# A change to a kernel

A Trainium2 kernel in raw Bass. Each change is traced through the code before it is run; then its result is given, and at the end why.

## The inputs

From the reference program:

~~~python
D_MODEL = 1024
BATCH = 1
SEQ = 256
DEPTH = 2
GRID_W = 64
CTX_LEN = 256
HEAD_DIM = 64
ATTN_WIDTH = D_MODEL // 2
N_Q_HEADS = ATTN_WIDTH // HEAD_DIM
N_KV_HEADS = N_Q_HEADS // 4
GQA_GROUP = N_Q_HEADS // N_KV_HEADS
KV_WIDTH = N_KV_HEADS * HEAD_DIM
POOL_WINDOWS = (2, 4, 8, 16)
N_POOL_GROUPS = len(POOL_WINDOWS)
POOL_WIDTH = D_MODEL // 4
POOL_GROUP = POOL_WIDTH // N_POOL_GROUPS
N_FOURIER_GROUPS = 4
FOURIER_WIDTH = D_MODEL // 4
FOURIER_GROUP = FOURIER_WIDTH // N_FOURIER_GROUPS
MIX_WIDTH = ATTN_WIDTH + POOL_WIDTH + FOURIER_WIDTH
Q_END = ATTN_WIDTH
K_END = Q_END + KV_WIDTH
KV_END = K_END + KV_WIDTH
POOL_END = KV_END + POOL_WIDTH
IN_WIDTH = POOL_END + FOURIER_WIDTH
D_FF = -(-8 * D_MODEL // (3 * 256)) * 256
Q_BLOCK = 128
ROPE_THETA = 10000.0
EPS = 1e-6
DEPTH_2 = 1
D_MIX = D_MODEL
D_ATT = D_MIX // 2
ATT_HEAD_DIM = 64
ATT_HEADS = D_ATT // ATT_HEAD_DIM
D_MLSTM = D_MIX - D_ATT
MLSTM_HEADS = 4
MLSTM_HEAD_DIM = D_MLSTM // MLSTM_HEADS
def setup_inputs(seed=0):
    out = dict(first_inputs(seed))
    for name, value in second_inputs(seed + 1).items():
        if name != "x":
            out[name + "_2"] = value
    return out
def setup_inputs(seed=0):
    import zlib
    import numpy as np
    out = dict(_drawn_inputs(seed))
    spreads = {}
    factors = {'b_ada': 2.732,
     'g_mix': 4.772,
     'g_ffn': 2.847,
     'q_gain': 8.0,
     'k_gain': 8.0,
     'pool_scale': 6.508,
     'b_ada_2': 3.596,
     'norm1_g_2': 8.0,
     'conv_b_2': 64.0,
     'attn_out_g_2': 8.0,
     'mlstm_out_g_2': 8.0,
     'norm2_g_2': 8.0,
     'b_rg_2': 8.0,
     'b_re_2': 34.337,
     'norm_f_g_2': 8.755}
    for name, (base, spread) in spreads.items():
        noise = np.random.default_rng([zlib.crc32(name.encode()), seed]).standard_normal(out[name].shape)
        drawn = base * np.exp(spread * noise) if base else spread * noise
        out[name] = jnp.asarray(drawn.astype(out[name].dtype))
    for name, factor in factors.items():
        out[name] = (out[name] * factor).astype(out[name].dtype)
    return out
~~~

## The kernel

This version passes the check below. Parts that the changes do not touch are left out, as marked.

~~~python
import numpy as np
import concourse.bass as bass
from concourse import mybir
F32 = mybir.dt.float32
F32R = mybir.dt.float32r
BF16 = mybir.dt.bfloat16
I32 = mybir.dt.int32
U32 = mybir.dt.uint32
ALU = mybir.AluOpType
ACT = mybir.ActivationFunctionType
AX = mybir.AxisListType
D = 1024
KT = 8
# ... lines 14 to 31 left out
def constants():
# ... lines 33 to 61 left out
    for w, win in enumerate((2, 4, 8, 16)):
# ... lines 63 to 104 left out
        self.slot, self.landed, self.fill, self.used, self.after = slot, landed, fill, None, None
# ... lines 106 to 117 left out
        load.after, self.inside[k] = self.inside[k], load
# ... lines 119 to 121 left out
    def __init__(self, parts, n, N, pair=None):
        self.parts, self.n, self.N, self.out, self.pair, self.bank, self.after = parts, n, N, None, pair, None, None
def fm(ap, k):
    return ap.rearrange("p (k n) -> p k n", k=k)
def block_program(nc, A):
    def sem(name):
        return nc.alloc_semaphore(name)
# ... lines 129 to 132 left out
    XT = at("XT", [128, KT, 512], F32, oX)
    HH = at("HH", [128, KT, 512], F32R, oH)
    HL = at("HL", [128, KT, 512], F32R, oH + 16 * KB)
# ... lines 136 to 143 left out
    TMP = [at(f"TMP{i}", [128, 512], F32, oZ + 2 * KB * i) for i in range(8)]
    RES = at("RES", [128, S_END], F32, oS)
    ONES = at("ONES", [128, 128], F32, oS + 3072)
# ... lines 147 to 152 left out
    SC = at("SC", [128, KT, 32], F32, oS + 8864)
# ... lines 154 to 156 left out
    HSQ = [at(f"HSQ{q}", [128, 512], F32, oG + 6 * KB + 2 * KB * q) for q in range(5)]
# ... lines 158 to 163 left out
    P1 = [at(f"P{i}", [128, 512], F32, o) for i, o in enumerate(
# ... lines 165 to 207 left out
    WR = at("WR", [128, 8, 36], F32, oZ + 16 * KB)
    RB = at("RB", [128, 36], F32, oZ + 16 * KB + 1152)
    RT = at("RT", [128, 1700], F32, oZ)
    INTS = at("INTS", [128, 32], I32, oZ + 6912)
    WS4 = at("WS4", [128, N_BLOCKS], F32, oZ + 7168)
    PW = at("PW", [128, 4, 128], F32, oZ + 8 * KB)
    QW2 = at("QW2", [128, 4, N_BLOCKS], F32, oZ + 10 * KB)
    DG = at("DG", [128, 4, 128], F32, oZ + 11 * KB)
    GSR = at("GSR", [128, 2, 256], F32, oZ + 14 * KB)
    H2T = at("H2T", [128, 2, 1024], F32, o2)
    G8T = at("G8T", [8, 128], F32, oG + 8 * KB)
    G2Q = at("G2Q", [128, 256], F32, oG + 9 * KB)
    NFB = at("NFB", [128, 1024], F32, oG + 10 * KB)
    XG = [at(f"XG{i}", [128, 8, 256], F32, oH + 8 * KB * i) for i in range(2)]
    SLOT = [at(f"SLOT{i}", [128, 2, 256], F32, oH + 16 * KB + 2 * KB * i) for i in range(2)]
    SB_T = [at(f"SBT{i}", [128, 256], F32, oH + 20 * KB + KB * i) for i in range(3)]
    U = [at(f"U{i}", [128, 256], F32, oH + 23 * KB + KB * i) for i in range(2)]
    SIL = at("SIL", [128, 4, 32], F32, oH + 25 * KB)
    HT = [at(f"HT{i}", [128, 4, 32], F32, oH + 26 * KB + 512 * i) for i in range(2)]
    Y = [at(f"Y{i}", [128, 256], F32, oH + 27 * KB + KB * i) for i in range(2)]
    ZERO = at("ZERO", [128, 512], BF16, o2 + 25792)
    SS = at("SS", [128, 2, 4], F32, oH + 29 * KB)
    RS = at("RS", [128, 2], F32, oH + 29 * KB + 64)
    JUNK = [at(f"JUNK{i}", [128, 256], F32, oH + KB * i) for i in range(8)]
    OUT = at("OUT", [128, 2, 1024], F32, oR + 24 * KB)
    PS = [nc.alloc_psum_tensor(f"ps{i}", [128, 512], F32) for i in range(8)]
    ident = RES[:, S_ID:S_BD]
    bd = RES[:, S_BD:S_COS]
    cos1, sin1 = RES[:, S_COS:S_SIN], RES[:, S_SIN:S_END]
    rb = TMP[7]
    V2 = 2
    d_ring = [sem(f"d_ring{k}") for k in range(SLOTS)]
    d_cs = sem("d_cs")
    d_res, d_vec, d_wp, d_two, d_wr, d_out = (sem(n) for n in ("d_res", "d_vec", "d_wp", "d_two", "d_wr", "d_out"))
    s_init, s_vt, s_xt, s_x0, s_sc = (sem(n) for n in ("s_init", "s_vt", "s_xt", "s_x0", "s_sc"))
    s_amm, s_at, s_atr, s_mod = (sem(n) for n in ("s_amm", "s_at", "s_atr", "s_mod"))
    s_sqa, s_sqd, s_sum, s_ln, s_rstd, s_sg, s_t, s_affa, s_affp, s_hh, s_hl = (
        sem(n) for n in ("s_sqa", "s_sqd", "s_sum", "s_ln", "s_rstd", "s_sg", "s_t", "s_affa", "s_affp", "s_hh", "s_hl"))
    s_wh, s_wl, s_mm, s_xr = (sem(n) for n in ("s_wh", "s_wl", "s_mm", "s_xr"))
    s_evi, s_ztr, s_z = (sem(n) for n in ("s_evi", "s_ztr", "s_z"))
    s_hsq, s_hnm, s_hln, s_hex, s_hnd, s_rp, s_rope = (
        sem(n) for n in ("s_hsq", "s_hnm", "s_hln", "s_hex", "s_hnd", "s_rp", "s_rope"))
    s_sco, s_max, s_ex, s_rcp, s_nrm, s_tn, s_pt, s_pv = (
        sem(n) for n in ("s_sco", "s_max", "s_ex", "s_rcp", "s_nrm", "s_tn", "s_pt", "s_pv"))
    s_ot, s_gh, s_gl, s_mx, s_dm = (sem(n) for n in ("s_ot", "s_gh", "s_gl", "s_mx", "s_dm"))
    s_silu, s_gu, s_fh, s_fl = (sem(n) for n in ("s_silu", "s_gu", "s_fh", "s_fl"))
    s_tab, s_cs, s_cv, s_cvs, s_gt, s_ao, s_m2h, s_m2l, s_mla, s_mld, s_mlp = (
        sem(n) for n in ("s_tab", "s_cs", "s_cv", "s_cvs", "s_gt", "s_ao", "s_m2h", "s_m2l", "s_mla", "s_mld", "s_mlp"))
# ... lines 256 to 262 stand in the diff
    s_ints, s_fsq, s_fr, s_fo, s_half = (sem(n) for n in ("s_ints", "s_fsq", "s_fr", "s_fo", "s_half"))
    ring = Ring(SLOTS)
    def token_load(name):
        return ring.plan(lambda e, k: e.dma_start(R[k][:, :].rearrange("p (a d) -> p a d", a=2),
                                                  A[name][0].rearrange("(a p) d -> p a d", p=128)).then_inc(d_ring[k], 16))
    def column_load(src, c0, n):
        v = src.rearrange("(k p) n -> p k n", p=128)
        return ring.plan(lambda e, k: e.dma_start(fm(R[k][:, 0:8 * n], 8), v[:, :, c0:c0 + n]).then_inc(d_ring[k], 16))
    def down_load(src, k0, kn, c0):
        v = src.rearrange("(k p) n -> p k n", p=128)
        return ring.plan(lambda e, k: e.dma_start(fm(R[k][:, 0:kn * 256], kn), v[:, k0:k0 + kn, c0:c0 + 256])
                         .then_inc(d_ring[k], 16))
    def pair_rows(src):
        return [src[256 * g:256 * g + 256].rearrange("(k p) n -> p k n", p=64) for g in range(2)]
    def out_load(src, c0):
        lo, hi = pair_rows(src)
        rest = src[512:1024].rearrange("(k p) n -> p k n", p=128)
        def fill(e, k):
            dst = fm(R[k][:, :], 8)
            e.dma_start(dst[0:64, 0:4, :], lo[:, :, c0:c0 + 256]).then_inc(d_ring[k], 16)
            e.dma_start(dst[64:128, 0:4, :], hi[:, :, c0:c0 + 256]).then_inc(d_ring[k], 16)
            e.dma_start(dst[:, 4:8, :], rest[:, :, c0:c0 + 256]).then_inc(d_ring[k], 16)
        return ring.plan(fill, parts=3)
    def const_load(name, n):
        return ring.plan(lambda e, k: e.dma_start(R[k][:, 0:n], A[name]).then_inc(d_ring[k], 16), hold=True)
    tiles, ada = [], []
    ada_src = [A["w_ada"][0], A["w_ada"][1], A["w_ada_2"][0]]
    def ada_load(src):
        return ring.plan(lambda e, k: e.dma_start(R[k][:, :], src).then_inc(d_ring[k], 16))
    def plan_ada(n):
        for a in range(len(ada), len(ada) + n):
            c, k = 2048 * (a // 8 % 3), a % 8
            load = ada_load(ada_src[a // 24][128 * k:128 * k + 128, c:c + 2048])
            load.used = (s_amm, a + 1)
            ada.append(load)
    def plan_tiles(src, cols, N, fill=0, each=8):
        for j, c in enumerate(cols):
            if c % 256 == 0 or each == 4:
                if each == 8:
                    load = column_load(src, c, 256)
            t = len(tiles)
            tiles.append(Tile([(load, 128 * (c // 128 % 2), 8)], 128, N[j] if isinstance(N, list) else N))
            load.used = (s_wl, t + 1)
            plan_ada(fill)
    def plan_queries(src, j, N):
        v = src.rearrange("(k p) n -> p k n", p=128)[:, :, 0:512].rearrange("p k (h c) -> p k h c", h=2)
        def fill(e, k):
            dst = R[k][:, :].rearrange("p (k h n) -> p k h n", k=8, h=2)
            for g in range(2):
# ... lines 312 to 322 left out
        N = 512 if i == 0 else 256
# ... lines 324 to 371 left out
    for j, (name, m) in enumerate(pieces):
# ... lines 373 to 406 left out
    for j, (name, m) in enumerate(pieces):
# ... lines 408 to 416 left out
    ROWS2 = {j: q for q, j in enumerate(j for j, (name, m) in enumerate(pieces) if name in ("va", "v"))}
    last_in = {}
    for t, tile in enumerate(tiles):
        j = t - first_of["in2"]
        tile.bank = t % 4 if j < 0 else j if j < 4 else (j - 4) % 3 if j < N_IN2 else (j - N_IN2) % 4
        tile.after = last_in.get(tile.bank)
# ... lines 423 to 447 left out
    def dve_start(e):
        e.memset(ONES[:, :], 1.0).then_inc(s_init, 1)
# ... lines 450 to 453 left out
        for k in range(KT):
# ... lines 455 to 468 left out
    def pe_start(e):
        e.wait_ge(d_res, 16)
        for k in range(KT):
# ... lines 472 to 485 left out
    def pool_mixer_weights(e, layer):
# ... lines 487 to 493 left out
        for k, name in enumerate(("w_pool", "w_four")):
            for g in range(4):
                h = 64 * (g % 2)
                e.dma_start(WPF[h:h + 64, 2 * k + g // 2, h:h + 64], A[name][layer, g]).then_inc(d_wp, 16)
    def pe_ada(e, a):
        load, k = ada[a], a % 8
        e.wait_ge(d_ring[load.slot], load.landed)
        if a == 0:
            e.wait_ge(s_sc, 1)
        elif k == 0:
            e.wait_ge(s_at, a // 8)
        for g in range(4):
            last = e.matmul(PS[6][32 * g:32 * g + 32, :], SC[:, k, :], R[load.slot][:, 512 * g:512 * g + 512], start=(k == 0),
                            stop=(k == 7))
        last.then_inc(s_amm, 1)
    def act_ada(e, b):
        e.wait_ge(s_amm, 8 * b + 8)
        if b:
            e.wait_ge(s_atr, b)
        if b == 6:
            e.wait_ge(s_mm, first_of["in", 1])
        elif b == 5:
            e.wait_ge(s_mm, first_of["gu", 0, 0] + 4)
        e.activation((AT8 if b == 8 else AT)[:, :], PS[6][:, :], ACT.Copy).then_inc(s_at, 1)
    def pe_ada_turn(e, b):
        e.wait_ge(s_at, b + 1)
        if b:
            e.wait_ge(s_mod, b)
            e.wait_ge(s_z, 1 if b == 1 else 5 if b < 6 else 10)
        else:
            e.wait_ge(s_init, 6)
        for j in range(4):
            last = e.transpose(PS[7][:, 128 * j:128 * j + 128], (AT8 if b == 8 else AT)[:, 128 * j:128 * j + 128], ident)
        last.then_inc(s_atr, 1)
    def dve_ada(e, b):
        which, c = b // 3, 16 * (b % 3)
        col = (V_BADA + 48 * which if which < 2 else V_BADA2) + c
        mod = MOD[:, which, c:c + 16, :].rearrange("p (g j) r -> p g j r", g=4)
        bias = VEC[:, col:col + 16].rearrange("p (g j) -> p g j", g=4).unsqueeze(3).to_broadcast([128, 4, 4, 3])
        e.wait_ge(s_atr, b + 1)
        e.tensor_tensor(mod, PS[7][:, :].rearrange("p (j g r) -> p g j r", j=4, g=4)[:, :, :, 0:3], bias, ALU.add).then_inc(s_mod, 1)
    def turned_at(a):
        return a // 8 - 1 if a % 8 == 1 and a not in (9, 49, 65) else None
    def pe_fill(e, a):
        if a < N_ADA:
            pe_ada(e, a)
            if turned_at(a) is not None:
                pe_ada_turn(e, turned_at(a))
    def act_fill(e, a):
        if a < N_ADA and a % 8 == 7:
            act_ada(e, a // 8)
    def dve_fill(e, a):
# ... lines 546 to 552 stand in the diff
        return (s_sqd, 4 * n - 2 + k // 2 + 1) if k % 2 else (s_sqa, 4 * n + 2 + k // 2 + 1)
# ... lines 554 to 576 stand in the diff
    def act_norm(e, n, N, pooled, cols, shift, dst=None):
        e.wait_ge(s_sg, n + 1)
        for k in range(KT):
            if n == 0 and k == 1:
                act_split(e, 1)
            e.wait_ge(s_t, 8 * n + k + 1)
            t = TMP[k % 7]
            to = t if dst is None else dst[:, k, :]
            e.activation(to[:, 0:cols], t[:, 0:cols], ACT.Identity, bias=shift(k), scale=SG[:, k, 0:1]).then_inc(s_affa, 1)
            if dst is None:
                e.wait_ge(s_affa, 8 * n + k + 1)
                if pooled:
                    e.wait_ge(s_affp, 8 * n + k + 1)
                e.activation(HH[:, k, 0:N], t[:, 0:N], ACT.Copy).then_inc(s_hh, 1)
    def pool_norm(e, n, shift):
        e.wait_ge(s_sg, n + 1)
        for k in range(0 if n else 1, KT):
            e.wait_ge(s_t, 8 * n + k + 1)
            if n == 0 and k == 1:
                e.wait_ge(s_affp, 1)
            t = TMP[k % 7][:, 256:512]
            e.tensor_scalar(t, t, SG[:, k, 1:2], shift(k), ALU.mult, ALU.add).then_inc(s_affp, 1)
    def dve_first_norm(e, scale):
        e.wait_ge(s_rstd, 1)
        for k in range(7):
            e.tensor_tensor(TMP[k][:, :], XT[:, k, :], rb[:, :], ALU.mult).then_inc(s_t, 1)
        dve_ada(e, 0)
        scale(e)
        e.wait_ge(s_sg, 1)
        e.wait_ge(s_t, 1)
        e.tensor_scalar(TMP[0][:, 256:512], TMP[0][:, 256:512], SG[:, 0, 1:2], MOD[:, 0, 0, 1:2], ALU.mult, ALU.add).then_inc(s_affp, 1)
        for k in range(KT):
            e.wait_ge(s_hh, k + 1)
            e.tensor_tensor(HL[:, k, :], TMP[k % 7][:, :], HH[:, k, :].bitcast(F32), ALU.subtract).then_inc(s_hl, 1)
            if k == 0:
                dve_high(e, 2)
                dve_high(e, 3)
                e.wait_ge(s_hl, 1)
                e.tensor_tensor(TMP[0][:, :], XT[:, 7, :], rb[:, :], ALU.mult).then_inc(s_t, 1)
    def dve_norm(e, n, N, scale, split=True, t0=None):
        scale(e)
        if t0 is not None:
            dve_high(e, t0 + 2)
            dve_high(e, t0 + 3)
        e.wait_ge(s_rstd, n + 1)
        for k in range(KT + 3):
            if k < KT:
                if k == 7:
                    e.wait_ge(*((s_hl, 8 * n + 1) if split else (s_affa, 8 * n + 1)))
                e.tensor_tensor(TMP[k % 7][:, 0:N], XT[:, k, 0:N], rb[:, 0:N], ALU.mult).then_inc(s_t, 1)
            if k >= 3 and split:
                j = k - 3
                e.wait_ge(s_hh, 8 * n + j + 1)
                e.tensor_tensor(HL[:, j, 0:N], TMP[j % 7][:, 0:N], HH[:, j, 0:N].bitcast(F32), ALU.subtract).then_inc(s_hl, 1)
# ... lines 631 to 652 left out
    def held(tag, load):
        return [at(f"{tag}{x}", [128, 8, 128], F32R, oR + 8 * KB * load.slot + 4 * KB * y) for y, x in enumerate("HL")]
    OUT2_ROOMS = [held("WQ", fourth)] + [[at(f"WO{j}{x}", [128, 8, 128], F32R, oH + 8 * KB * j + 4 * KB * y)
                                          for y, x in enumerate("HL")] for j in range(4)]
# ... lines 657 to 729 left out
        n, N = tile.n, tile.N
# ... lines 731 to 760 left out
                e.matmul(b[:, 0:N], room[t0 + j][0][:, k, :], xh(k, N), start=(k == 0), stop=False)
                e.matmul(b[:, 0:N], room[t0 + j][0][:, k, :], xl(k, N), start=False, stop=False)
        for j in range(4):
            b, N = bank_of(t0 + j), tiles[t0 + j].N
            e.wait_ge(s_wl, t0 + j + 1)
            for k in range(8):
                last = e.matmul(b[:, 0:N], room[t0 + j][1][:, k, :], xh(k, N), start=False, stop=(k == 7))
            last.then_inc(s_mm, 1)
    def pe_linear(e, t0, n, xh, xl, ready, after=None, mid=None):
        for j in range(n):
            if t0 not in fours:
                pe_tile(e, t0 + j, xh, xl, ready if j == 0 else None)
            elif j == 0:
                pe_four(e, t0, xh, xl, ready)
            elif j >= 4:
                pe_tile(e, t0 + j, xh, xl, None, None if mid is None else lambda: mid(j))
            if after is not None:
                after(j)
    def linear(split, e, t0, n, after=None, begun=0, then=None):
        for t in range(t0 + begun, t0 + 1):
            split(e, t)
        done = max(begun, 1)
        for j in range(n):
            ahead = j + 1 if t0 not in fours else j + 4 if j < 2 else j + 1
            if t0 == first_of["in2"]:
                ahead = j + 4 if j < 3 else j + 2
            elif t0 == t2:
                ahead = j + 4
            while done < min(ahead + 1, n):
                split(e, t0 + done)
                done += 1
            if j == n - 1 and then is not None:
                split(e, then)
            if j >= n - 2 and t0 == first_of["in2"]:
                split(e, t2 + j - n + 2)
            if after is not None:
                after(j)
    def act_linear(e, t0, n, after=None, begun=0, then=None):
        linear(act_split, e, t0, n, after, begun, then)
    def dve_linear(e, t0, n, after=None, begun=0, then=None):
        linear(dve_split, e, t0, n, after, begun, then)
    hh = lambda k, N: HH[:, k, 0:N]
    hl = lambda k, N: HL[:, k, 0:N]
    gh = lambda k, N: GH[:, k, 0:N]
    gl = lambda k, N: GL[:, k, 0:N]
    def dve_residual(e, t, key, i, j, gate, streams):
        e.wait_ge(s_mm, t + 1)
        for s in range(streams):
            sl = slice(256 * s, 256 * s + 256)
# ... lines 810 to 820 stand in the diff
    def act_in(e, i, j):
        t = first_of["in", i] + j
        N = tiles[t].N
        e.wait_ge(s_mm, t + 1)
        if j == 0:
            dst = KTr[:, 0:N]
        elif j in ROW_OF:
            z = ROW_OF[j]
            if z >= 3:
                e.wait_ge(s_ztr, 5 * i + z - 2)
            dst = ZT[z % 3][:, 0:N]
        else:
            dst = QT[:, j - 2, 0:N]
        e.activation(dst, bank_of(t)[:, 0:N], ACT.Copy).then_inc(s_evi, 1)
    def pe_rows(e, i, j):
        z, nt = ROW_OF[j], tiles[first_of["in", i] + j].N // 128
        e.wait_ge(s_evi, 10 * i + j + 1)
        e.wait_ge(s_mod, 6 if i else 1 if z == 0 else 2)
        if z:
            e.wait_ge(s_z, 5 * i + z)
        for a in range(nt):
            last = e.transpose(PS[7][:, 128 * a:128 * a + 128], ZT[z % 3][:, 128 * a:128 * a + 128], ident)
        last.then_inc(s_ztr, 1)
    def dve_rows(e, i, j):
        z, nt = ROW_OF[j], tiles[first_of["in", i] + j].N // 128
        e.wait_ge(s_ztr, 5 * i + z + 1)
        e.tensor_copy(Z[:, 0:nt, 128 * z:128 * z + 128], PS[7][:, 0:128 * nt].rearrange("p (a n) -> p a n", n=128))\
            .then_inc(s_z, 1)
    FILLS = {3: (8, 9, 10, 11), 4: (12, 13), 5: (14, 15), 6: (16, 17), 7: (18, 19), 8: (20, 21), 9: (22, 23)}
    def fills_of(i, j):
        return () if i else FILLS.get(j, ())
    def head_job(i, q):
        return (KTr[:, :], 512) if q == 0 else (QT[:, q - 1, 0:tiles[first_of["in", i] + 2].N], tiles[first_of["in", i] + 2].N)
    def act_head_square(e, i, q):
        src, n = head_job(i, q)
        e.wait_ge(s_evi, 10 * i + (q + 2 if q else 1))
        e.activation(HSQ[q][:, 0:n], src, ACT.Square).then_inc(s_hsq, 1)
    def pe_head_sums(e, i, queries):
        for q in range(1, 5) if queries else (0,):
            n = head_job(i, q)[1]
            out = PS[5][0:32, 0:n] if q == 0 else PS[4][32 * q - 32:32 * q, 0:n]
            e.wait_ge(s_hsq, 5 * i + q + 1)
            last = e.matmul(out, bd[:, 0:128:4], HSQ[q][:, 0:n], start=True, stop=True)
        last.then_inc(s_hnm, 1)
    def act_head_root(e, i, queries):
        n = head_job(i, 1)[1] if queries else 512
        root, sums = (RSQ[:, 0:n], PS[4][:, 0:n]) if queries else (RSK[:, :], PS[5][0:32, :])
        c = 4 * i + 2 * queries
        e.wait_ge(s_hnm, 2 * i + 1 + queries)
# ... lines 870 to 872 left out
    def dve_head_pick(e, i):
# ... lines 874 to 877 left out
        for h in range(2):
            e.tensor_scalar(HPK[:, 64 * h:64 * h + 64], ONES[:, 0:64], HPR[:, h:h + 1], None, ALU.mult).then_inc(s_hpk, 1)
# ... lines 880 to 1247 left out
    def pe_mixers(e, i):
# ... lines 1249 to 1252 left out
        for o, (S, x) in enumerate(MIX[i]):
# ... lines 1254 to 1282 left out
    def act_mixers(e, i):
        for o, (S, x) in enumerate(MIX[i]):
# ... lines 1285 to 1294 left out
    def dve_mixers(e, i):
        for o, (S, x) in enumerate(MIX[i]):
# ... lines 1297 to 1304 left out
                dve_split(e, first_of["out", i])
    def act_gu(e, i, half, j):
        t, m = first_of["gu", i, half] + j, j // 2
        N, g = tiles[t].N, 11 * (2 * i + half) + m
        T = TMP[m % 7][:, 0:N]
        if j % 2 == 0:
            e.wait_ge(s_mm, t + 1)
            if m >= 7:
                e.wait_ge(s_fl, g - 6)
            e.activation(T, bank_of(t)[:, 0:N], ACT.Silu).then_inc(s_silu, 1)
        else:
            e.wait_ge(s_gu, g + 1)
            e.activation(GH[:, m, 0:N], T, ACT.Copy).then_inc(s_fh, 1)
    def dve_gu(e, i, half, j):
        if j % 2 == 0:
            return
        t, m = first_of["gu", i, half] + j, j // 2
        N, g = tiles[t].N, 11 * (2 * i + half) + m
        T = TMP[m % 7][:, 0:N]
        e.wait_ge(s_mm, t + 1)
        e.wait_ge(s_silu, g + 1)
        e.tensor_tensor(T, bank_of(t)[:, 0:N], T, ALU.mult).then_inc(s_gu, 1)
        e.wait_ge(s_fh, g + 1)
        e.tensor_tensor(GL[:, m, 0:N], T, GH[:, m, 0:N].bitcast(F32), ALU.subtract).then_inc(s_fl, 1)
    def streams_of(i):
        return 2 if i == 0 else 1
    def normed(n):
        def ready(k):
            return (s_hl, 8 * n + k + 1)
        return ready
    def mixed(i):
        def ready(k):
            return (s_gl, (5 + k if k < 4 else 2 + 2 * k) if i == 0 else 17 + k)
        return ready
    def gated(i, half):
        def ready(k):
            return (s_fl, 11 * (2 * i + half) + k + 1)
        return ready
    def waiting(e, ready):
        return lambda k: e.wait_ge(*ready(k))
    GAP = {1: tuple(range(42, 48)), 2: tuple(range(48, 54)), 3: tuple(range(64, 68)), 4: tuple(range(68, 72))}
    def pe_layer(e, i):
        N = 512 if i == 0 else 256
        pe_linear(e, first_of["in", i], 10, hh, hl, waiting(e, normed(2 * i)), lambda j: pe_in_end(e, i, j),
                  lambda j: pe_in_mid(e, i, j))
        pe_attention(e, (2,) if i else (0, 1))
        pe_mixers(e, i)
        def sums(n, key):
            def after(j):
# ... lines 1354 to 1363 stand in the diff
            if j == 6 and i == 0:
                pe_ada_turn(e, 5)
        pe_linear(e, first_of["out", i], 8, gh, gl, waiting(e, mixed(i)), sums(2 * i + 1, ("out", i)))
        for half in range(2):
            pe_linear(e, first_of["gu", i, half], 22, hh, hl, waiting(e, normed(2 * i + 1)) if half == 0 else None,
                      None if half else gu_after)
            pe_linear(e, first_of["down", i, half], 8, gh, gl, waiting(e, gated(i, half)),
                      sums(2 * i + 2, None) if half else None)
    def act_layer(e, i):
        N, ns = (512, 2) if i == 0 else (256, 1)
        t0 = first_of["in", i]
        if i:
            act_split(e, t0 + 1)
            act_rstd(e, 2, 512, 2)
        else:
            act_ada(e, 0)
            act_split(e, t0)
        act_norm(e, 2 * i, 512, True, 256, lambda k: MOD[:, i, k, 0:1])
        act_linear(e, t0, 10, lambda j: act_in_end(e, i, j), begun=4)
        act_attention(e, (2,) if i else (0, 1))
        act_mixers(e, i)
        def sums(n, key):
            def add(k):
                if k % 2 == 0:
                    x_done(e, key, k, ns)
                act_square(e, n, k, N)
            return add
        def act_gu_end(half, j):
            act_gu(e, i, half, j)
            if half == 0 and j == 5 and i == 0:
                act_ada(e, 5)
            if i and half and j == 10:
                act_tables(e)
        t1 = first_of["gu", i, 0]
        act_linear(e, first_of["out", i], 8, sums(2 * i + 1, ("out", i)), begun=1, then=t1)
        act_split(e, t1 + 1)
        act_rstd(e, 2 * i + 1, N, 2 * i + 1)
        act_norm(e, 2 * i + 1, N, i == 0, 256, lambda k: MOD[:, i, 24 + k, 0:1])
        for half in range(2):
            act_linear(e, first_of["gu", i, half], 22, lambda j: act_gu_end(half, j), begun=1 if half else 4,
                       then=first_of["down", i, half])
            act_linear(e, first_of["down", i, half], 8, sums(2 * i + 2, ("down", i, 1)) if half else None,
                       begun=1, then=(first_of["in2"] if i else first_of["in", 1]) if half else first_of["gu", i, 1])
    def dve_layer(e, i):
        N, ns = (512, 2) if i == 0 else (256, 1)
        t0 = first_of["in", i]
        if i:
            dve_norm(e, 2, 512, both_scales(2, 1, 8, V_GMIX + 8), t0=t0)
        else:
            dve_first_norm(e, both_scales(0, 0, 8, V_GMIX))
        for t in range(t0 if i == 0 else t0 + 1, t0 + 4):
            dve_split(e, t)
        dve_linear(e, t0, 10, lambda j: dve_in_end(e, i, j), begun=4)
        dve_attention(e, (2,) if i else (0, 1))
        dve_mixers(e, i)
        e.wait_ge(s_mod, 3 * (i + 1))
        def residual(key, gate, n=None):
            def add(k):
                if k % 2:
                    x_done(e, key, k, ns)
                dve_square(e, n, k, N)
            def after(j):
                dve_residual(e, first_of[key] + j, key, i, j, gate, ns)
                if n == 3 and j == 2:
                    dve_ada(e, 7)
                if n is not None:
                    add(j)
            return after
        def dve_gu_end(half, j):
            dve_gu(e, i, half, j)
            if half == 0 and j == 6 and i == 0:
                dve_ada(e, 5)
            if i and half and j == 3:
                dve_angles(e)
            elif i and half and j == 5:
                dve_sine_part(e)
            elif i and half and j == 7:
                dve_cosine_part(e)
        t1 = first_of["gu", i, 0]
        dve_linear(e, first_of["out", i], 8, residual(("out", i), 16, 2 * i + 1), begun=1, then=t1)
        dve_norm(e, 2 * i + 1, N, both_scales(2 * i + 1, i, 32, V_GFFN + 8 * i), t0=t1)
        for t in range(t1 + 1, t1 + 4):
            dve_split(e, t)
        for half in range(2):
            dve_linear(e, first_of["gu", i, half], 22, lambda j: dve_gu_end(half, j), begun=1 if half else 4,
                       then=first_of["down", i, half])
            dve_linear(e, first_of["down", i, half], 8, residual(("down", i, half), 40, 2 * i + 2 if half else None),
                       begun=1, then=(first_of["in2"] if i else first_of["in", 1]) if half else first_of["gu", i, 1])
    def pool_second(e):
        e.wait_ge(s_mx, 30)
        e.dma_start(POSI[:, :], A["positions_2"][0].partition_broadcast(128)).then_inc(d_two, 16)
        e.dma_start(EB[:, 2:4], A["k_two"][:, B_FREQ:B_FREQ + 2]).then_inc(d_two, 16)
        for j in range(2):
            e.dma_start(EB[0:4, 4 + j:5 + j], A["b_gate_2"][0][4 * j:4 * j + 4].rearrange("(h o) -> h o", o=1)).then_inc(d_two, 16)
        e.wait_ge(s_mm, first_of["in2"])
        e.dma_start(TWO[:, :], A["k_two"]).then_inc(d_two, 16)
    LIM = 3.1415925
    ang, nn, rr, rc, mk = (TMP[j][:, 256:512] for j in range(5))
    cos2, sin2 = cos1, sin1
    def dve_angles(e):
        e.wait_ge(d_two, 64)
        e.tensor_copy(ang, POSI[:, :]).then_inc(s_tab, 1)
        e.wait_ge(s_tab, 1)
        e.tensor_scalar(ang, ang, EB[:, 2:3], None, ALU.mult).then_inc(s_tab, 1)
        e.wait_ge(s_tab, 2)
        e.tensor_scalar(nn, ang, float(1 / (2 * np.pi)), 12582912.0, ALU.mult, ALU.add).then_inc(s_tab, 1)
        e.wait_ge(s_tab, 3)
        e.tensor_scalar(nn, nn, 12582912.0, None, ALU.subtract).then_inc(s_tab, 1)
    def dve_sine_part(e):
        c1 = 6.28125
        c2 = float(np.float32(np.round((2 * np.pi - c1) * 2 ** 20) / 2 ** 20))
        c3 = float(2 * np.pi - c1 - c2)
        for q, (c, src) in enumerate(((c1, ang), (c2, rr), (c3, rr))):
            e.wait_ge(s_tab, 4 + q)
            e.scalar_tensor_tensor(rr, nn, -c, src, ALU.mult, ALU.add).then_inc(s_tab, 1)
        e.wait_ge(s_tab, 7)
        e.tensor_scalar(rr, rr, LIM, -LIM, ALU.min, ALU.max).then_inc(s_tab, 1)
    def dve_cosine_part(e):
        e.wait_ge(s_tab, 8)
        e.tensor_scalar(rc, rr, float(np.pi / 2), None, ALU.add).then_inc(s_tab, 1)
        e.wait_ge(s_tab, 9)
        e.tensor_scalar(mk, rc, float(np.pi), float(-2 * np.pi), ALU.is_gt, ALU.mult).then_inc(s_tab, 1)
        e.wait_ge(s_tab, 10)
        e.tensor_tensor(rc, rc, mk, ALU.add).then_inc(s_tab, 1)
        e.wait_ge(s_tab, 11)
        e.tensor_scalar(rc, rc, LIM, -LIM, ALU.min, ALU.max).then_inc(s_tab, 1)
    def act_tables(e):
        e.wait_ge(s_tab, 8)
        e.activation(sin2, rr, ACT.Sin).then_inc(s_cs, 1)
        e.wait_ge(s_tab, 12)
        e.activation(cos2, rc, ACT.Sin).then_inc(s_cs, 1)
    def act_copy2(e, j):
        t, (name, m) = first_of["in2"] + j, pieces[j]
        if name == "g":
            return
        e.wait_ge(s_mm, t + 1)
        src = bank_of(t)[:, 0:256]
        if name == "qa":
            e.activation(QA[:, m, :], src, ACT.Copy, scale=0.125).then_inc(s_evi, 1)
        elif name == "ka":
            e.activation(KA[:, m, :], src, ACT.Copy).then_inc(s_evi, 1)
        elif name in ("va", "v"):
            q = ROWS2[j]
            if q >= 2:
                e.wait_ge(s_ztr, 10 + q - 1)
            e.activation(ZU[q % 2], src, ACT.Copy).then_inc(s_evi, 1)
# ... lines 1510 to 1542 left out
    def dve_gates(e):
        t = first_of["in2"] + 4
        e.wait_ge(s_mm, t + 1)
        for x, dst in enumerate((GI, GF)):
            e.tensor_scalar(dst[:, :], bank_of(t)[32 * x:32 * x + 4, 0:256], EB[0:4, 4 + x:5 + x], None, ALU.add).then_inc(s_gt, 1)
    def pe_rotary2(e, m):
# ... lines 1549 to 1556 left out
        for x, src in enumerate((QA, KA)):
            last = e.matmul(PS[3 + 3 * (m % 2)][:, 256 * x:256 * x + 256], TWO[:, B_R2:B_R2 + 128], src[:, m, :], start=True, stop=True)
        last.then_inc(s_rp, 1)
    def dve_rotary2(e, m):
        e.wait_ge(s_rp, 6 + m + 1)
        e.wait_ge(s_cs, 2)
        for x, src in enumerate((QA, KA)):
# ... lines 1564 to 1628 left out
    def dve_in2_end(e, j):
        if j == 6:
            dve_ada(e, 8)
        if j == 5:
            e.memset(QKM[:, :, 0:3], 0.0).then_inc(s_tab, 1)
            for h in range(4):
                e.tensor_scalar(SEL[:, h, :], ONES[0:4, :], ident[0:4, h:h + 1], None, ALU.mult).then_inc(s_tab, 1)
# ... lines 1636 to 1681 left out
    def act_gates(e):
# ... lines 1683 to 1687 left out
        e.activation(ab, ab, ACT.Ln, bias=ONES[0:4, 0:1]).then_inc(s_mla, 1)
# ... lines 1689 to 1721 left out
    def dve_gate_sums(e):
        ones4 = ONES[0:4, 0:128]
# ... lines 1724 to 1784 left out
    def pe_gate_columns(e):
        e.wait_ge(s_mla, 5)
        e.wait_ge(s_z, 18)
        for x, src in enumerate((bb, em)):
# ... lines 1789 to 1812 left out
    def pe_state(e, h):
# ... lines 1814 to 1817 left out
        e.matmul(PS[3][:, 384:385], KW[:, h, :], ONES[:, 0:1], start=True, stop=True).then_inc(s_mc, 1)
    def pe_heads(e, h):
# ... lines 1820 to 1830 left out
        for c in range(2):
            sl = slice(128 * c, 128 * c + 128)
            last = e.matmul(PS[5][:, 256 + c:257 + c], SWt[:, h, sl], ONES[:, 0:1], start=True, stop=(c == 0))
# ... lines 1834 to 1859 left out
    def pe_router_rows(e):
# ... lines 1861 to 1863 left out
        e.matmul(PS[4][:, 256:292], ONES[:, :], TS[:, :], start=True, stop=True).then_inc(s_fp, 1)
# ... lines 1865 to 1884 left out
    def pe_raw_logits(e, ks):
        for k in ks:
            for a in range(2):
                last = e.matmul(PS[6 + a][:, 0:36], XT[:, k, 128 * a:128 * a + 128], WRS[:, k, :], start=(k == 0), stop=(k == KT - 1))
        if k == KT - 1:
# ... lines 1890 to 1916 left out
    def act_second(e):
# ... lines 1918 to 1927 left out
        def after(j):
            if j == 3:
                e.wait_ge(s_warm, 5)
                e.activation(EB[:, 1:2], ONES[:, 0:1], ACT.Sqrt).then_inc(s_warm, 1)
# ... lines 1932 to 1984 left out
    class Experts:
        def __init__(self, tag, base, n, rooms):
            self.base, self.n, self.rooms = base, n, rooms
            names = ("slot", "gath", "xg", "used", "u", "tu", "si", "h", "y", "st1", "st", "gb")
            (self.slot, self.gath, self.xg, self.used, self.u, self.tu, self.si, self.h, self.y, self.st1, self.st, self.gb) = (
                sem(f"s_{tag}_{name}") for name in names)
# ... lines 1991 to 2005 left out
    d_more = [sem(f"d_more{q}") for q in range(len(MORE))]
    R += [at(f"R{SLOTS + q}", [128, 2048], F32, off) for q, (off, _) in enumerate(MORE)]
# ... lines 2008 to 2015 left out
        load.after, latest[k] = latest[k], load
# ... lines 2017 to 2029 left out
    d_x = [sem(f"d_x{k}") for k in range(SLOTS)]
# ... lines 2031 to 2082 left out
    def pe_counts(e):
# ... lines 2084 to 2087 left out
        e.matmul(PS[4][:, 32:64], ONES[:, :], A01[:, 0, :], start=False, stop=True)
        e.matmul(PS[4][:, 64:96], ONES[:, :], A01[:, 0, :], start=True, stop=False)
        e.matmul(PS[4][:, 64:96], ONES[:, :], A01[:, 1, :], start=False, stop=True).then_inc(s_cnt, 1)
    def pe_slots(e):
# ... lines 2092 to 2094 left out
        for q in range(4):
            c = 256 * (q % 2) + 128 * (q // 2)
            last = e.matmul(PS[6][:, c:c + 128], ONES[:, :], DG[:, q, :], start=True, stop=True)
        last.then_inc(s_rtp, 1)
    def dve_router(e):
# ... lines 2100 to 2142 left out
        e.wait_ge(s_cnt, 1)
# ... lines 2144 to 2156 left out
        e.tensor_tensor_scan(TX, ONES[:, 0:32], IND, 0.0, ALU.mult, ALU.add).then_inc(s_rtd, c.up())
# ... lines 2158 to 2255 left out
    def pe_first_gather(e):
        e.wait_ge(s_rta, 8)
        e.wait_ge(X0.slot, 4)
        for k in range(KT):
# ... lines 2260 to 2266 left out
    def act_first_gather(e):
        e.wait_ge(s_fd, 7)
        for k in range(KT):
# ... lines 2270 to 2511 left out
    def act_final(e, X, n):
        e.wait_ge(X.si, n)
        e.activation(EB[:, 1:2], ONES[:, 0:1], ACT.Sqrt).then_inc(s_fr, 1)
# ... lines 2515 to 2521 left out
        e.wait_ge(s_fr, 2)
        e.wait_ge(s_fo, 4)
        e.activation(OUT[:, 1, 0:512], OUT[:, 1, 0:512], ACT.Copy, scale=RS[:, 1:2]).then_inc(s_half, 1)
        e.wait_ge(s_half, 1)
        e.wait_ge(s_fo, 6)
        e.dma_start(A["out"][0][128:256, :], OUT[:, 1, :]).then_inc(d_out, 16)
    def dve_final(e):
        e.wait_ge(d_nf, 16)
        for g in range(4):
            e.wait_ge(s_fsq, 2 * g + 2)
            if g == 3:
                e.tensor_reduce(RS[:, :], SS[:, :, :], AX.X, ALU.add).then_inc(s_rs, 1)
                e.wait_ge(s_rs, 1)
                e.tensor_scalar(RS[:, :], RS[:, :], 1.0 / D, EPS, ALU.mult, ALU.add).then_inc(s_rs, 1)
                e.wait_ge(s_rs, 2)
                e.reciprocal(RS[:, :], RS[:, :]).then_inc(s_rs, 1)
            sl = slice(256 * g, 256 * g + 256)
            e.tensor_tensor(OUT[:, :, sl], PS[g][:, :].rearrange("p (a n) -> p a n", a=2),
                            NFB[:, sl].unsqueeze(1).to_broadcast([128, 2, 256]), ALU.mult).then_inc(s_fo, 1)
        e.wait_ge(s_fr, 2)
        e.wait_ge(s_fo, 4)
        e.tensor_scalar(OUT[:, 0, :], OUT[:, 0, :], RS[:, 0:1], None, ALU.mult).then_inc(s_fo, 1)
        e.tensor_scalar(OUT[:, 1, 512:1024], OUT[:, 1, 512:1024], RS[:, 1:2], None, ALU.mult).then_inc(s_fo, 1)
    with nc.Block() as block:
        @block.vector
        def _(e):
            dve_start(e)
            for k in range(KT):
                e.wait_ge(s_x0, k + 1)
                dve_square(e, 0, k, 512)
            dve_layer(e, 0)
            dve_layer(e, 1)
            dve_second(e)
            dve_router(e)
            dve_experts(e, X0, LAST - 1)
            where_crowded(e, dve_alone, dve_crowded)
        @block.scalar
        def _(e):
            act_start(e)
            e.wait_ge(s_x0, 6)
            act_square(e, 0, 5, 512)
            act_rstd(e, 0, 512, 0)
            act_layer(e, 0)
            act_layer(e, 1)
            act_second(e)
            act_router(e)
            act_experts(e, X0, LAST - 1)
            where_crowded(e, act_alone, act_crowded)
        @block.tensor
# ... lines 2571 to 2577 stand in the diff
            pe_layer(e, 0)
            pe_layer(e, 1)
            pe_second(e)
            pe_router(e)
            pe_experts(e, X0, LAST - 1)
            where_crowded(e, pe_alone, pe_crowded)
        @block.gpsimd
        def _(e):
# ... lines 2586 to 2593 stand in the diff
        @block.sync
        def _(e):
            for load in tok:
                load.fill(e, load.slot)
            load_vectors(e, 1)
            for load in ring.loads[2:]:
                if load.fill is not None and load.after is not None:
                    e.wait_ge(*load.after.used)
                if load.fill is not None:
                    load.fill(e, load.slot)
            where_crowded(e, sp_alone, sp_crowded)
            e.wait_ge(d_nf, 16)
            for k in range(SLOTS):
                e.wait_ge(d_ring[k], latest[k].landed)
            for q in range(len(MORE)):
                e.wait_ge(d_more[q], latest[SLOTS + q].landed)
            e.wait_ge(d_res, 16)
            e.wait_ge(d_cs, 16)
            e.wait_ge(d_vec, N_VEC)
            e.wait_ge(d_wp, 256)
            e.wait_ge(d_two, 80)
            e.wait_ge(d_wr, 64)
_INS = ("x", "c", "ctx", "c_ctx", "w_ada", "b_ada", "g_mix", "g_ffn", "w_in", "q_gain", "k_gain", "w_pool",
        "pool_scale", "w_four", "w_out", "w_gate_up", "w_down", "c_2", "positions_2", "w_ada_2", "b_ada_2",
        "norm1_g_2", "w_in_2", "b_gate_2", "conv_w_2", "conv_b_2", "attn_out_g_2", "mlstm_out_g_2", "w_out_2",
        "norm2_g_2", "w_rg_2", "b_rg_2", "w_re_2", "b_re_2", "w1_2", "w3_2", "w2_2", "norm_f_g_2")
_OUTS = [((1, 256, 1024), "float32")]
def kernel(**inputs):
    import numpy as _np
    import concourse.bacc as _bacc
    from concourse import mybir as _mybir
    from concourse.bass_utils import run_bass_kernel_spmd as _run
    nc = _bacc.Bacc("TRN2", target_bir_lowering=False, num_devices=1)
    arrays, args = {}, {}
    for name, a in [(n, inputs[n]) for n in _INS] + sorted(constants().items()):
        a = _np.ascontiguousarray(a)
        arrays[f"in_{name}_dram"] = a
        args[name] = nc.dram_tensor(f"in_{name}_dram", a.shape, _mybir.dt.from_np(a.dtype), kind="ExternalInput").ap()
    shape, dtype = _OUTS[0]
    args["out"] = nc.dram_tensor("out_0_dram", shape, _mybir.dt.from_np(_np.dtype(dtype)), kind="ExternalOutput").ap()
    block_program(nc, args)
    r = _run(nc, [arrays], core_ids=[0])
    return r.results[0]["out_0_dram"]
~~~

## The check

Each version is built for the chip and then run in the instruction-level simulator with its race detector on. The run must end, and the outputs must be finite and agree with the reference within bounds. A version can fail by a data race, a semaphore race, a deadlock, NaN or inf, wrong values, a read of memory that it has not written, or a refusal by the build. The simulator fills memory that was never written with NaN and refuses most reads of bytes that still belong to an earlier tile.

## Change 1, to the kernel above

~~~diff
--- before.py
+++ after.py
@@ -256,7 +256,7 @@
     s_rtp, s_rta, s_rtd, s_zero, s_close, s_g2, s_rs, d_nf = (
         sem(n) for n in ("s_rtp", "s_rta", "s_rtd", "s_zero", "s_close", "s_g2", "s_rs", "d_nf"))
     s_mc, s_mn, s_num, s_hq, s_hr, s_hf, s_mt = (sem(n) for n in ("s_mc", "s_mn", "s_num", "s_hq", "s_hr", "s_hf", "s_mt"))
-    s_cnt = sem("s_cnt")
+    s_cnt, s_acc = sem("s_cnt"), sem("s_acc")
     s_fd, s_fp, s_fq, s_r5, s_root = (sem(n) for n in ("s_fd", "s_fp", "s_fq", "s_r5", "s_root"))
     s_cvt, s_warm, s_wd = sem("s_cvt"), sem("s_warm"), sem("s_wd")
     s_kq, s_hbc, s_hpk = sem("s_kq"), sem("s_hbc"), sem("s_hpk")
@@ -546,7 +546,7 @@
         if a < N_ADA and turned_at(a) is not None:
             dve_ada(e, turned_at(a))
     def square_of(n, k):
-        return TMP[k % 4] if n else TMP[k] if k < 7 else HSQ[0]
+        return TMP[(0, 1, 2, 3, 0, 2, 3, 0)[k]] if n else TMP[k] if k < 7 else HSQ[0]
     def square_done(n, k):
         if n == 0:
             return (s_sqa, k + 1) if k < 6 else (s_sqd, k - 5)
@@ -554,23 +554,36 @@
     def act_square(e, n, k, N):
         if k % 2 == 0 if n else k < 6:
             if n and k >= 4:
-                e.wait_ge(s_sum, 8 * n + k - 3)
+                e.wait_ge(s_acc, 5 * n + k - 8)
             e.activation(square_of(n, k)[:, 0:N], XT[:, k, 0:N], ACT.Square).then_inc(s_sqa, 1)
     def dve_square(e, n, k, N):
         if k % 2 if n else k >= 6:
             if n and k >= 4:
-                e.wait_ge(s_sum, 8 * n + k - 3)
+                e.wait_ge(s_acc, 5 * n + k - 8)
             e.tensor_tensor(square_of(n, k)[:, 0:N], XT[:, k, 0:N], XT[:, k, 0:N], ALU.mult).then_inc(s_sqd, 1)
-    def pe_sum(e, n, k, N):
-        e.wait_ge(*square_done(n, k))
-        e.matmul(PS[5][:, 0:N], ONES[:, :], square_of(n, k)[:, 0:N], start=(k == 0), stop=(k == KT - 1)).then_inc(s_sum, 1)
+    def pool_sums(e, n, N):
+        e.wait_ge(*square_done(n, 1))
+        for a, k in enumerate((0, 2, 3, 4, 5)):
+            e.wait_ge(*square_done(n, k))
+            if a:
+                e.wait_ge(s_acc, 5 * n - 5 + a)
+            e.tensor_tensor(TMP[1][:, 0:N], TMP[1][:, 0:N], square_of(n, k)[:, 0:N], ALU.add).then_inc(s_acc, 1)
+    def pe_first_sum(e, k):
+        e.wait_ge(*square_done(0, k))
+        e.matmul(PS[5][:, :], ONES[:, :], square_of(0, k)[:, :], start=(k == 0), stop=(k == KT - 1)).then_inc(s_sum, 1)
+    def pe_sum(e, n, N):
+        e.wait_ge(s_acc, 5 * n)
+        e.matmul(PS[5][:, 0:N], ONES[:, :], TMP[1][:, 0:N], start=True, stop=False).then_inc(s_sum, 1)
+        for k in (6, 7):
+            e.wait_ge(*square_done(n, k))
+            e.matmul(PS[5][:, 0:N], ONES[:, :], square_of(n, k)[:, 0:N], start=False, stop=(k == 7)).then_inc(s_sum, 1)
     def act_warm(e, w):
         if w:
             e.wait_ge(s_warm, w)
         e.activation(EB[:, 1:2], ONES[:, 0:1], ACT.Ln).then_inc(s_warm, 1)
     def act_rstd(e, n, N, w):
         act_warm(e, w)
-        e.wait_ge(s_sum, 8 * n + 8)
+        e.wait_ge(s_sum, 8 + 3 * n)
         e.activation(rb[:, 0:N], PS[5][:, 0:N], ACT.Ln, bias=EB[:, 0:1], scale=1.0 / D).then_inc(s_ln, 1)
         e.wait_ge(s_ln, n + 1)
         e.activation(rb[:, 0:N], rb[:, 0:N], ACT.Exp, scale=-0.5).then_inc(s_rstd, 1)
@@ -810,11 +823,6 @@
             col = V2 if i == 2 else s
             e.scalar_tensor_tensor(XT[:, j, sl], bank_of(t)[:, sl], MOD[:, i, gate + j, col:col + 1], XT[:, j, sl],
                                    ALU.mult, ALU.add).then_inc(s_xr, 1)
-    def late(j, add):
-        if j:
-            add(j - 1)
-        if j == KT - 1:
-            add(j)
     def x_done(e, key, j, streams):
         e.wait_ge(s_xr, XR[key] + streams * (j + 1))
     ROW_OF = {1: 0, 6: 1, 7: 2, 8: 3, 9: 4}
@@ -1354,10 +1362,11 @@
                 fills = GAP.get(n, ()) if j == KT - 1 else ()
                 if n == 3 and j == 1:
                     pe_ada_turn(e, 7)
-                for a in fills[0:2]:
+                for a in fills[0:1]:
                     pe_fill(e, a)
-                late(j, lambda k: pe_sum(e, n, k, N))
-                for a in fills[2:]:
+                if j == KT - 1:
+                    pe_sum(e, n, N)
+                for a in fills[1:]:
                     pe_fill(e, a)
             return after
         def gu_after(j):
@@ -2571,7 +2580,7 @@
         def _(e):
             pe_start(e)
             for k in range(KT):
-                pe_sum(e, 0, k, 512)
+                pe_first_sum(e, k)
             for a in range(8):
                 pe_ada(e, a)
             pe_ada_turn(e, 0)
@@ -2586,8 +2595,12 @@
             pool_mixer_weights(e, 0)
             pool_norm(e, 0, lambda k: MOD[:, 0, k, 1:2])
             pool_mixer_weights(e, 1)
+            pool_sums(e, 1, 512)
             pool_norm(e, 1, lambda k: MOD[:, 0, 24 + k, 1:2])
+            pool_sums(e, 2, 512)
             pool_norm(e, 2, lambda k: MOD[:, 1, k, 1:2])
+            pool_sums(e, 3, 256)
+            pool_sums(e, 4, 256)
             pool_second(e)
             pool_squares_a(e)
             pool_router(e)
~~~

### Trace

1. The hunks, in order.
 - Hunk 1 allocates one more semaphore, `s_acc`.
 - Hunk 2: `square_of` for n>=1 now maps k=0..7 to TMP 0,1,2,3,0,2,3,0.
 - Hunk 3: squares k>=4 wait on `s_acc` at 5n+k-8. New `pool_sums` folds squares 0,2,3,4,5 into TMP[1] on GpSimd. `pe_first_sum` keeps the eight matmuls for n=0, and `pe_sum` does three matmuls into PS[5]. `act_rstd` waits `s_sum` at 8+3n.
 - Hunk 4 removes `late`.
 - Hunk 5: in `pe_layer`, one fill precedes the sum instead of two, and the sum is issued only at j=7.
 - Hunk 6: the tensor block calls `pe_first_sum`.
 - Hunk 7: the gpsimd block gets `pool_sums` for n=1,2 before the matching `pool_norm` calls, and for n=3,4 between `pool_norm(e, 2, ...)` and `pool_second(e)`.

2. Hunk 1. One more semaphore counts against the 256 on the core, of which some are reserved. The total cannot be formed because several allocations stand in left-out lines. No fault is shown.

3. `s_acc` values. `pool_sums` makes five adds per n. For n=1 it waits for square 1 (`s_sqd` 3) and square 0 (`s_sqa` 7), adds, and `s_acc`=1. Then a=1 waits 5-5+1=1 and adds TMP[2], giving 2. Next a=2 adds TMP[3] (3), a=3 adds TMP[0] with square 4 (4), and a=4 adds TMP[2] with square 5 (5). For n=4 the values run 16 to 20. `pe_sum` waits 5n, which is 5 and 20. The counts agree.

4. Is a square overwritten before its add has read it? For n=1, square 4 goes to TMP[0] and waits 5+4-8=1, the add of square 0. Square 5 goes to TMP[2] and waits 2, the add of square 2. Square 6 goes to TMP[3] and waits 3, the add of square 3. Square 7 goes to TMP[0] and waits 4, the add of square 4. For n=4, square 7 waits 19, and the fourth add of that round brings 15+4=19. Each overwrite follows its reader, so this closes.

5. Is TMP[1] safe? Square 1 is written by DVE, and `e.wait_ge(*square_done(n, 1))` stands before the first add. Each later in-place add waits on the previous add's completion increment. The PE waits for the fifth. The next printed writer of TMP[1] is `dve_norm`, after `e.wait_ge(s_rstd, n + 1)`. That follows the `Ln`, which follows `s_sum` 8+3n, whose matmuls include the read of TMP[1]. Closed. Squares 0..3 use the same TMP 0..3 as before, so their first writes touch no new buffer.

6. Arithmetic and operands. TMP[1] holds squares 1,0,2,3,4,5. Squares 6 and 7 come by matmul from TMP[3] and TMP[0]. All eight are present once. The three matmuls use start=True, then False, then False with stop at k=7, all over the same columns of PS[5]. The GpSimd adds are fp32, SBUF to SBUF, with all inputs starting at partition 0. The Trainium skill's PSUM page bars GpSimd from PSUM, and no operand here is in PSUM.

7. `s_sum` values. Eight increments for n=0, then three per n: 11, 14, 17, 20. `act_rstd` waits 8, 11, 14, 17, 20. They agree. Whether another left-out line waits on `s_sum`, or calls `late`, is not printed, and nothing is concluded from that.

8. Does the later `pe_sum` block its own squares? In `out` of layer 0, the PE finishes all eight tiles, runs fill 42, then waits `s_acc` 5. The squares need `s_xr`, raised by `dve_residual` after `s_mm`, and those increments precede the wait. The fills touch PS[6] and PS[7] in the printed lines, not PS[5]. No cycle here.

9. The GpSimd order for n=1 and n=2. `pool_sums(e, 1, 512)` precedes `pool_norm(e, 1, ...)`. That norm waits `s_sg` 2 and can only come after the sums, so the order fits. For n=2 the same holds: the squares arise in `down` of layer 0, half 1, before norm 2. `pool_sums(e, 3, 256)` waits for squares made in `out` of layer 1. At that time the GpSimd queue formerly had moved on to `pool_second`. Does anything up to those squares need `pool_second`? Its first line is `e.wait_ge(s_mx, 30)`, so it starts around the mixers of layer 1. The printed consumers of `d_two` come later, in `gu`. The n=3 call closes on the printed lines.

10. Does anything before the squares of n=4 need `pool_second`? `pool_sums(e, 4, 256)` opens with `e.wait_ge(*square_done(4, 1))`. Since k=1 is odd, that is `s_sqd` at 4*4-2+0+1 = 15. DVE increments `s_sqd` twice for n=0 (k=6,7) and four times each for n=1,2,3, which makes 14. The 15th is `dve_square(e, 4, 1, 256)`. It runs in `residual(("down", i, half), 40, 2 * i + 2 if half else None)` with i=1, half=1.

11. The DVE queue before that point. `dve_layer(e, 1)` runs `dve_linear` over `gu` with half=1 first, and there `if i and half and j == 3: dve_angles(e)`. `dve_angles` begins with `e.wait_ge(d_two, 64)`. The increments of `d_two` in `pool_second` are 16 for `POSI`, 16 for `EB[:, 2:4]`, 32 for the two gate biases and 16 for `TWO`, 80 in all. The closing `e.wait_ge(d_two, 80)` of the sync block equals that sum, so no other issuer contributes.

12. Could the GpSimd queue reach those DMAs anyway? The gpsimd block is one instruction stream: `pool_sums(e, 3, 256)`, `pool_sums(e, 4, 256)`, `pool_second(e)`. A DMA is issued only after the sequencer passes the waits in front of it, and the Trainium skill's DMA page puts the wait on the issuing sequencer. So `POSI` is not loaded until `s_sqd` reaches 15.

13. The cycle closes. GpSimd waits for `s_sqd` 15. DVE is held at `d_two` 64 (value 0) at j=3 of the last `gu`, before any `down` residual of that half. `d_two` rises only behind the GpSimd wait. ACT joins, since `act_tables` at j=10 waits `s_tab` 8. The PE stalls too: DVE no longer makes `s_fl` or weight splits. Before the change, `pool_second` followed `pool_norm(e, 2, ...)` directly, so `d_two` rose independently of the n=4 squares.

14. Weighing. The sums, their buffers and their counts hold for every n. The placement of `pool_sums(e, 4, 256)` ahead of `pool_second(e)` gives a wait cycle between GpSimd and DVE that no schedule avoids. It is met in layer 1, gate/up half 1, before any output is written. No race or unwritten read was found ahead of it. The forecast is a deadlock.

Verdict before the run: it deadlocks (chance of passing: 2 in 100).

### Result

The version deadlocked.

~~~text
DeadlockException: Deadlock detected!
simulate(): machine quiescent with 28 timeline(s) still parked — deadlock:
  core 0 I-10183: parked on SemWait { wait: SyncWait { sync_type: semaphore, id: 136, ant_name: Some("s_wl"), wait_mode: sem_ge_imm, wait_value: Some(132), wait_reg: None }, receive_overhead_ns: 29 }
  core 0 I-1532: parked on SemWait { wait: SyncWait { sync_type: semaphore, id: 112, ant_name: Some("d_two"), wait_mode: sem_ge_imm, wait_value: Some(64), wait_reg: None }, receive_overhead_ns: 7 }
[cut]
~~~

## Trying a fix

Steps 10 to 13 found this: DVE is parked on `d_two` 64 in `dve_angles`, behind `pool_sums(e, 4, 256)` on GpSimd. `s_wl` 132 is tile 131, gate/up half 1, j=5, unsplit by DVE. The sums belong after the first four DMAs, before the `s_mm` wait.

~~~diff
--- before.py
+++ after.py
@@ -1465,4 +1465,5 @@
         for j in range(2):
             e.dma_start(EB[0:4, 4 + j:5 + j], A["b_gate_2"][0][4 * j:4 * j + 4].rearrange("(h o) -> h o", o=1)).then_inc(d_two, 16)
+        pool_sums(e, 4, 256)
         e.wait_ge(s_mm, first_of["in2"])
         e.dma_start(TWO[:, :], A["k_two"]).then_inc(d_two, 16)
@@ -2601,5 +2602,4 @@
             pool_norm(e, 2, lambda k: MOD[:, 1, k, 1:2])
             pool_sums(e, 3, 256)
-            pool_sums(e, 4, 256)
             pool_second(e)
             pool_squares_a(e)
~~~

Four DMAs now bring `d_two` to 64 before the n=4 sums. Placing the sums after all of `pool_second` would deadlock again: DVE square 5 waits `s_acc` 17 before splitting down tile 7, which `s_mm` at `first_of["in2"]` needs. `TWO` still rises to 80 afterwards. Angles use columns 256:512 of TMP, the sums 0:256. The remaining risk is a left-out TMP writer or `s_sum` wait; no printed line shows one. Chance of passing: 88 in 100.

The patched version passed the check.

The pass confirms that four DMAs ahead of the n=4 sums end the wait cycle; the patched version was not run on a chip. The patch cures the fault and keeps all four `pool_sums` calls on GpSimd, but the `TWO` load now stands behind the n=4 adds. The placement after all of `pool_second`, called a deadlock, was not run. The reading of tile 131 rests partly on left-out lines: the tile plan and the set `fours`.

## Why change 1 failed

An in-order stream must issue whatever another engine needs to produce a result before it waits for that result. Here the odd squares of n=4, square 1 among them, come from DVE, which first needs DMAs that only `pool_second` issues. In the kernel before the change no GpSimd wait on those squares stood before `pool_second`.

A chip would hang too: the code's semaphore waits cannot be satisfied, and the Trainium skill's page on debugging hangs names such waits as a cause. No chip run is shown.

The trace in hindsight. The forecast was right, and steps 10 to 13 decided it. Step 13 is false in its reason for ACT, "`act_tables` at j=10 waits `s_tab` 8": ACT never reaches j=10, because `act_gu` at j=5 waits for an `s_gu` increment that DVE, held after j=3, does not make. Step 5 goes beyond the printed lines in "The next printed writer of TMP[1] is `dve_norm`" as far as n=4 goes: the printed `dve_norm` calls cover n=1, 2 and 3, and what follows norm 4 is left out. Step 8 holds on the printed lines of `pe_fill`, `pe_ada` and `dve_residual`; the bodies of the tile matmuls are partly left out. The trace named no second fault. The patched version keeps the counts and buffers of the sums, so their soundness in the simulator is settled by its pass.

To carry over. When work that waits on another engine's results is inserted into an in-order engine stream, list every DMA and increment queued behind it, and check that neither the producing engine nor any engine it depends on needs one of them before it can make those results.
